# A change to a kernel

A Trainium2 kernel in raw Bass. Each change is traced through the code before it is run; then its result is given, and at the end why.

## The inputs

From the reference program:

~~~python
D_MODEL = 1024
BATCH = 1
SEQ = 1024
DEPTH = 1
DEC_BATCH = 8
DEC_SEQ = 8
PAST_LEN = 4096
PAGE_SIZE = 128
HEAD_DIM = 64
W_A = D_MODEL // 2
W_B = D_MODEL // 4
W_C = D_MODEL // 4
W_MIX = W_A + W_B + W_C
H_A = W_A // HEAD_DIM
KV_A = 2
REP_A = H_A // KV_A
Q_COLS = H_A * HEAD_DIM
KV_COLS = KV_A * HEAD_DIM
L_CMP = 32
SEL_BLOCK = 64
TOP_K = 16
N_LOCAL_FORCED = 2
FORCE_SCORE = 1.0e4
WINDOW = 512
WIN_QBLK = 128
SEL_QBLK = 64
CONV_B = 31
GN_GROUPS = 4
CONV_C = 4
LRU_BLOCKS = 4
LRU_BW = W_C // LRU_BLOCKS
LRU_C = 8.0
NUM_BUCKETS = 32
MAX_DISTANCE = 128
SM_SCALE = HEAD_DIM ** -0.5
EPS = 1e-6
NEG = -1e30
_SIZES = (Q_COLS, KV_COLS, KV_COLS, KV_COLS, KV_COLS, KV_COLS, KV_COLS, 3 * H_A, W_A, 2 * W_B, W_B, W_C, W_C)
D_IN = Q_COLS + 6 * KV_COLS + 3 * H_A + W_A + 3 * W_B + 2 * W_C
kernel_name = 'hymba_nsa_conformer_rglru_step'
~~~

The reference program's inputs, by name, type and shape:

~~~text
x_prompt: float32 [1, 1024, 1024]
x_sample: float32 [8, 8, 1024]
cache_cmp_k: float32 [1, 320, 128, 2, 64]
cache_cmp_v: float32 [1, 320, 128, 2, 64]
cache_sel_k: float32 [1, 320, 128, 2, 64]
cache_sel_v: float32 [1, 320, 128, 2, 64]
cache_win_k: float32 [1, 8, 512, 2, 64]
cache_win_v: float32 [1, 8, 512, 2, 64]
state_conv_b: float32 [1, 8, 30, 256]
state_conv_c: float32 [1, 8, 3, 256]
state_rglru: float32 [1, 8, 256]
page_table: int32 [8, 32]
rel_bias: float32 [32, 8]
g_pre: float32 [1, 1024]
g_post: float32 [1, 1024]
w_in: float32 [1, 1024, 3096]
w_out: float32 [1, 1024, 1024]
w_cmp_k: float32 [1, 32, 64]
w_cmp_v: float32 [1, 32, 64]
conv_b_w: float32 [1, 31, 256]
conv_b_b: float32 [1, 256]
gn_gain: float32 [1, 256]
gn_bias: float32 [1, 256]
w_pw_b: float32 [1, 256, 256]
conv_c_w: float32 [1, 4, 256]
conv_c_b: float32 [1, 256]
w_lru_a: float32 [1, 4, 64, 64]
b_lru_a: float32 [1, 256]
w_lru_x: float32 [1, 4, 64, 64]
b_lru_x: float32 [1, 256]
lru_lambda: float32 [1, 256]
~~~

## The kernel

This version passes the check below. Parts that the changes do not touch are left out, as marked.

~~~python
from contextlib import ExitStack
import numpy as np
import concourse.bass as bass
from concourse import mybir
F32 = mybir.dt.float32
I32 = mybir.dt.int32
ALU = mybir.AluOpType
ACT = mybir.ActivationFunctionType
X = mybir.AxisListType.X
P = 128
D = 1024
T = 1024
NB = 8
DS = 8
S = NB * DS
TOK = T + S
NT = T // P
KD = D // P
HD = 64
G = 2
R = 4
H = G * R
PAST = 4096
PAGE = 128
NPAGE = PAST // PAGE
WIN = 512
L_CMP = 32
SEL = 64
NBLK = PAST // SEL
NCB = PAST // L_CMP
# ... lines 31 to 36 left out
NEG = -1e30
FORCE = 1e4
Q = S
# ... lines 40 to 46 left out
GLU_V, GLU_G, XC, ZB, ZC, QT, KC, VC, KS, VS, KW, VW, ZA = 0, 2, 4, 6, 8, 10, 14, 15, 16, 17, 18, 19, 20
# ... lines 48 to 51 left out
PAR_AT, NPAR = columns(PAR_COLS)
CST_AT, NCST = columns(CST_COLS)
NEAR = 4
# ... lines 55 to 119 left out
    b2, g, t, r = row // Q, row // 32 % G, row // R % DS, row % R
    o = np.zeros((P, 4, 3, P), np.float32)
    for pr in range(4):
# ... lines 123 to 127 left out
def program(nc, dram, outs, scratch):
    with ExitStack() as ctx:
        def sb(name, shape, dt=F32):
            return ctx.enter_context(nc.sbuf_tensor(name, shape, dt))
        def sem(name):
            return ctx.enter_context(nc.semaphore(name))
# ... lines 134 to 142 left out
        FREE = at["proj"] + 6 * TOK
# ... lines 144 to 147 left out
        proj_flat = main("proj")
        proj = proj_flat.rearrange("p (c t) -> p c t", c=NPROJ)
# ... lines 150 to 154 left out
        par = sb("par", [P, NPAR])
# ... lines 156 to 161 left out
        ident = c_("ident")
        pages = sb("pages", [P, NB], I32)
        row16 = sb("row16", [P, NB], I32)
        row8 = sb("row8", [P, NB, 2], I32)
# ... lines 166 to 172 left out
        vcn = sb("vcn", [P, NB, P])
# ... lines 174 to 179 left out
        late = sb("late", [P, 1536])
# ... lines 181 to 191 left out
        def bank(b, n=1):
            return PS[:, 512 * b:512 * (b + n)]
# ... lines 194 to 215 left out
        SEM = {}
# ... lines 217 to 648 left out
        def pe_startup(pe):
            pe.wait_ge(ld_cst, 16)
            def turn(n):
                pe.wait_ge(x_scaled, n + 1)
                rows = P if n < NT else S
                for h in range(2):
                    m = 2 * n + h
                    if m >= 2:
                        pe.wait_ge(xt_done, m - 1)
                    for k in range(4):
                        kk = 4 * h + k
                        last = pe.transpose(bank(6 + m % 2)[:, k * P:k * P + rows], xn[0:rows, n, kk * P:(kk + 1) * P], ident[0:rows, 0:rows])
                    last.then_inc(x_turned, 1)
# ... lines 662 to 766 left out
        def carve(a, n):
            return MAIN[:, a:a + n]
# ... lines 769 to 784 left out
        kd = carve(0, 2 * PAST).rearrange("p (b n) -> p b n", b=2)
        vd = carve(X0, 2 * PAST).rearrange("p (b n) -> p b n", b=2)
        selectors = carve(at["proj"] + 2 * TOK, 4 * 3 * P)
        NEW = PAST
        NEW_W = PAST + 3 * DS
        SN = PAST + 4 * DS + WIN
# ... lines 791 to 800 stand in the diff
        kct = late[:, 0:NB * P]
# ... lines 802 to 809 stand in the diff
        kcb, vc4 = extb_flat[:, 64:128], extb_flat[:, 128:256]
        mc, lc, top8 = extc_flat[:, 0:64], extc_flat[:, 64:128], extc_flat[:, 128:144]
        vn = cwb
        halves = carve(a1 + 8016, 256)
        pair4 = halves.rearrange("p (a n) -> p a n", a=4)
        kcn_flat = kcn[:, :, :].rearrange("p b c -> p (b c)")
# ... lines 816 to 835 stand in the diff
                eng.wait_ge(proj_sb[s], i)
        def pe_natural(pe):
            wait_projections(pe)
            for n in range(9):
                w = P if n < NT else S
# ... lines 841 to 846 left out
        def act_natural(act):
            for n in range(9):
# ... lines 849 to 851 left out
                act.activation(o, i, ACT.Copy).then_inc(SEM["nat_sb"], 1)
        def wait_natural(eng):
            eng.wait_ge(SEM["nat_sb"], 9)
        def sp_natural(sp):
            for k, key in enumerate(("win_k", "win_v")):
                sp.dma_start(outs[11 + 2 * k][0, :, 0:WIN - DS].rearrange("b w g d -> b w (g d)"), dram[key][:, DS:, :]).then_inc(out_done, 16)
            wait_natural(sp)
            for s, o in ((2, 2), (3, 4), (4, 6), (0, 8)):
                sp.dma_start(outs[o][0, 0].rearrange("(n p) g d -> p n (g d)", p=P), nat[:, s, 0:NT, :]).then_inc(SEM["nat_out"], 16)
                sp.dma_start(outs[o + 1][0].rearrange("b t g d -> (b t) (g d)"), nat[0:S, s, 8, :]).then_inc(SEM["nat_out"], 16)
            for s, o in ((5, 10), (1, 12)):
                sp.dma_start(outs[o][0, 0].rearrange("(n p) g d -> p n (g d)", p=P), nat[:, s, NT - WIN // P:NT, :]).then_inc(SEM["nat_out"], 16)
# ... lines 864 to 894 left out
        def act_prompt_values(act):
            posted(act, M_VC)
            act.activation(vct, mail_bank(M_VC)[:, 0:P], ACT.Copy).then_inc(taken[M_VC % 2], 1)
# ... lines 898 to 906 left out
        def dve_prompt_cmp(dve):
            dve.wait_ge(taken[(M_PC + 3) % 2], (M_PC + 3) // 2 + 1)
            rows = sc.rearrange("p (h n) -> p h n", n=32)
# ... lines 910 to 915 left out
            dve.tensor_tensor(rows, rows, spread(mc), ALU.subtract).then_inc(SEM["cmp_max"], 1)
        def dve_prompt_norm(dve):
            rows = sc.rearrange("p (h n) -> p h n", n=32)
# ... lines 919 to 964 left out
        def dve_decode_queries(dve):
# ... lines 966 to 968 left out
            for g in range(G):
                rows = slice(g * HD, (g + 1) * HD)
# ... lines 971 to 997 left out
        def dve_decode_scores(dve):
# ... lines 999 to 1005 left out
            bias = dec_bias[:, 0:NCB].rearrange("p (o n) -> p o n", o=1).to_broadcast([P, 4, P])
# ... lines 1007 to 1011 left out
        def dve_decode_norm(dve):
# ... lines 1013 to 1020 left out
            two = scd.rearrange("p a (n k) -> p a n k", k=2)
# ... lines 1022 to 1074 left out
        STEPS, TILE_STEPS, TILE_PARTS, PARTS = [], {}, {}, []
# ... lines 1076 to 1089 left out
        NS = len(STEPS)
# ... lines 1091 to 1099 left out
        SIDE = []
# ... lines 1101 to 1104 left out
        SIDE = sorted(SIDE, key=lambda x: (x[0], -x[1]))
# ... lines 1106 to 1120 left out
        def act_pairs(act):
# ... lines 1122 to 1128 left out
            def exp(k):
                i, c, br, k0, nk_, kind, r0, heads = STEPS[k]
                for g in range(G):
                    act.wait_ge(SEM["s_max"], 2 * k + g + 1)
                    for h in range(heads):
                        u = c * 8 + (r0 + h) * 2 + g
                        last = act.activation(prob[:, k % 2, g, h * nk_ * P:(h + 1) * nk_ * P], score_set(k, g)[:, h * nk_ * P:(h + 1) * nk_ * P],
                                              ACT.Exp, scale=-1.0, bias=peaks_p[:, i % 2, u:u + 1], accum_out=sums[:, i % 2, u:u + 1])
                    last.then_inc(SEM["p_sb"], 1)
# ... lines 1138 to 1148 left out
        def dve_pairs(dve):
            def peak(k):
                i, c, br, k0, nk_, kind, r0, heads = STEPS[k]
                n = width(k)
                dve.wait_ge(SEM["s_ps"], k + 1)
                for g in range(G):
                    s = score_set(k, g)[:, 0:n]
                    u0 = c * 8 + r0 * 2 + g
                    m = peaks_p[:, i % 2, u0:u0 + 2 * heads - 1:2]
                    h = 1 + g * R + r0
                    if heads == 1 and kind == "near":
                        if n == 512:
                            v = s.rearrange("p (a n) -> p a n", a=2)
                            dve.tensor_tensor_reduce(v, v, diag[:, 0:h + 1:h, :], 1.0, BIG, ALU.add, ALU.min, m).then_inc(SEM["s_max"], 1)
                        else:
                            dve.tensor_tensor(s[:, n - 2 * P:], s[:, n - 2 * P:], diag[:, h, :], ALU.add)
                            dve.drain()
                            dve.tensor_reduce(m, s, X, ALU.min).then_inc(SEM["s_max"], 1)
                    else:
                        v = s.rearrange("p (h n) -> p h n", h=heads)
                        if kind == "near":
                            dve.tensor_tensor(v, v, diag[:, h:h + heads, 2 * P - nk_ * P:], ALU.add)
                            dve.drain()
                        if kind == "edge":
                            dve.tensor_tensor(v, v, c_("winmask").rearrange("p (o n) -> p o n", o=1).to_broadcast([P, heads, P]), ALU.add)
                            dve.drain()
                        dve.tensor_reduce(m, v, X, ALU.min).then_inc(SEM["s_max"], 1)
# ... lines 1176 to 1182 left out
                dve.tensor_copy(oraw[:, i % 2, c, :], bank(6)).then_inc(SEM["o_sb2"], 1)
# ... lines 1184 to 1195 left out
            def weights(i):
                pk, gp, w, top = views(i)
                l = sums[:, i % 2, 0:8 * TILE_PARTS[i]]
                gate = gate_n[:, i, H:3 * H].rearrange("p (b g r) -> p b r g", b=2, g=G)
# ... lines 1200 to 1218 left out
            def side(m):
# ... lines 1220 to 1224 left out
                    dve.tensor_copy(oo[:, i % 2, :], bank(7)).then_inc(SEM["side_sb"], 1)
                else:
                    o = oraw[:, i % 2, c, :]
                    dve.tensor_tensor(o, o, bank(7), ALU.mult).then_inc(SEM["side_sb"], 1)
# ... lines 1229 to 1246 left out
        def pool_pairs(pool):
            pool.wait_ge(SEM["za_silu"], 2)
            added = 0
            for m, (at_, i, kind, c) in enumerate(SIDE):
                if kind == "weight":
                    pool.wait_ge(SEM["side_sb"], m + 1)
# ... lines 1253 to 1256 left out
                    if c == TILE_PARTS[i] - 1:
                        pool.wait_ge(SEM["mixing"], added)
                        z = proj[:, ZA:ZA + R, i * P:(i + 1) * P]
                        pool.tensor_tensor(z, oo[:, i % 2, :].rearrange("p (r q) -> p r q", r=R), z, ALU.mult).then_inc(SEM["oz"], 1)
        def pe_pairs(pe):
# ... lines 1262 to 1265 left out
            def scores(k):
                i, c, br, k0, nk_, kind, r0, heads = STEPS[k]
                if k >= 2:
                    pe.wait_ge(SEM["p_sb"], 2 * (k - 2) + 2)
                for h in range(heads):
                    for g in range(G):
                        rows = slice(g * HD, (g + 1) * HD)
                        last = pe.matmul(score_set(k, g)[:, h * nk_ * P:(h + 1) * nk_ * P], proj[rows, QT + r0 + h, i * P:(i + 1) * P],
                                         proj[rows, (KS, KW)[br], k0 * P:(k0 + nk_) * P], start=True, stop=True)
                last.then_inc(SEM["s_ps"], 1)
            def turn(k):
                for g in range(G):
                    pe.wait_ge(SEM["p_sb"], 2 * k + g + 1)
                    if k >= 1:
                        pe.wait_ge(SEM["t_sb"], 2 * (k - 1) + g + 1)
                    for e in range(width(k) // P):
                        last = pe.transpose(bank(4 + g)[:, e * P:(e + 1) * P], prob[:, k % 2, g, e * P:(e + 1) * P], ident)
                    last.then_inc(SEM["t_ps"], 1)
            def values(k):
                i, c, br, k0, nk_, kind, r0, heads = STEPS[k]
                if r0 == 0 and PART_NO[i, c] > 0:
                    pe.wait_ge(SEM["o_sb2"], PART_NO[i, c])
                for g in range(G):
                    pe.wait_ge(SEM["t_sb"], 2 * k + g + 1)
                for e in range(nk_):
                    for g in range(G):
                        p = probt[:, k % 2, g, 0:width(k)].rearrange("p (h e q) -> p h e q", h=heads, e=nk_)[:, :, e, :]
                        o = bank(6)[g * HD:(g + 1) * HD, r0 * P:(r0 + heads) * P].rearrange("p (h q) -> p h q", h=heads)
                        last = pe.matmul(o, nat[:, br, k0 + e, g * HD:(g + 1) * HD], p, start=(e == 0), stop=(e == nk_ - 1))
                last.then_inc(SEM["pv_ps"], 1)
            def side(m):
                at_, i, kind, c = SIDE[m]
                if m > 0:
                    pe.wait_ge(SEM["side_sb"], m)
# ... lines 1300 to 1312 left out
            for k in range(LAST + 1):
                if 1 <= k <= NS:
                    values(k - 1)
                for m, item in enumerate(SIDE):
                    if item[0] == k:
                        side(m)
                if k < NS:
                    turn(k)
# ... lines 1321 to 1531 stand in the diff
        gpost_s = late[:, D:D + 512]
        xo = carve(X0, 3 * D).rearrange("p (b n) -> p b n", b=3)
        yb = carve(X0 + 3 * D, 2 * D).rearrange("p (b n) -> p b n", b=2)
        junk = carve(X0 + 5 * D, 512)
# ... lines 1536 to 1538 left out
        def x_parts(m, out):
            n, b = OUT[m], m % 3
            if n < NT:
                full = (outs[0][0] if out else dram["x_prompt"])[n * P:(n + 1) * P, :]
                return [(xo[:, b, h * 512:(h + 1) * 512], full[:, h * 512:(h + 1) * 512]) for h in range(2)]
            full = outs[1].rearrange("b t d -> (b t) d") if out else dram["x_sample"]
            return [(xo[S * h:S * (h + 1), b, 0:512], full[:, h * 512:(h + 1) * 512]) for h in range(2)]
# ... lines 1546 to 1558 stand in the diff
                for h, (here, there) in enumerate(x_parts(m, True)):
                    if h < HALVES[m]:
                        sp.wait_ge(SEM["y_out"], DONE[m] + h + 1)
# ... lines 1562 to 1564 left out
                    for here, there in x_parts(m + 3, False):
                        sp.dma_start(here, there).then_inc(xo_ld[m % 3], 16)
            for b in range(3):
# ... lines 1568 to 1574 stand in the diff
                if n < NT:
                    for h in range(2):
                        for k in range(KD):
# ... lines 1578 to 1580 left out
                        if h == 0 and m > 0 and OUT[m - 1] == NT:
                            pe.wait_ge(SEM["y_sq"], DONE[m])
                            for o in range(2):
                                for a in range(2):
# ... lines 1585 to 1597 stand in the diff
                    act.drain()
                    sq = ssq[:, 0:1] if n == NT else ssq[:, 1 + 2 * (m % 2) + h:2 + 2 * (m % 2) + h]
                    act.activation(junk, bank(2 * (m % 2) + h), ACT.Square, accum_out=sq).then_inc(SEM["y_sq"], 1)
                act.wait_ge(SEM["y_ms"], m + 1)
                act.activation(rstd[:, m:m + 1], rstd[:, m:m + 1], ACT.Sqrt).then_inc(SEM["y_rt"], 1)
        def dve_output(dve):
            dve.wait_ge(SEM["ld_gp"], 48)
            for m, n in enumerate(OUT):
# ... lines 1606 to 1615 left out
                else:
                    one, two = ssq[:, 1 + 2 * (m % 2):2 + 2 * (m % 2)], ssq[:, 2 + 2 * (m % 2):3 + 2 * (m % 2)]
# ... lines 1618 to 1621 left out
                    dve.scalar_tensor_tensor(root, two, 1.0 / D, root, ALU.mult, ALU.add).then_inc(SEM["y_ms"], 1)
# ... lines 1623 to 1826 left out
def lay_out(i):
# ... lines 1828 to 1845 left out
    rows = np.concatenate([pair(0, r) for r in range(R)] + [np.arange(512, 1024)])
# ... lines 1847 to 1849 left out
    def blocks(w):
        o = np.zeros((P, 2, P), np.float32)
        for c in range(2):
            for h in range(2):
                o[h * HD:(h + 1) * HD, c, h * HD:(h + 1) * HD] = w[2 * c + h]
        return o.reshape(P, -1)
    par = dict(g_pre=i["g_pre"][0].reshape(KD, P).T, conv_b_b=per_channel(i["conv_b_b"][0]),
# ... lines 1857 to 1862 left out
    return {
# ... lines 1864 to 1872 left out
        "w_out": k_major(w_out[rows]),
        "g_post": i["g_post"],
        "rel_bias": i["rel_bias"],
        "pages": np.repeat(i["page_table"].T, PAGE // L_CMP, 0),
        "w_cmp_k": i["w_cmp_k"].reshape(1, -1), "w_cmp_v": i["w_cmp_v"].reshape(1, -1),
# ... lines 1878 to 1884 stand in the diff
_WIN_P, _WIN_S = (1, 1, WIN, G, HD), (1, NB, WIN, G, HD)
_OUTS = [(1, T, D), (NB, DS, D)] + [_KV_P, _KV_S] * 4 + [_WIN_P, _WIN_S] * 2 \
    + [(1, 1, CB_W - 1, 256), (1, NB, CB_W - 1, 256), (1, 1, CC_W - 1, 256), (1, NB, CC_W - 1, 256), (1, 1, 256), (1, NB, 256)]
def kernel(**inputs):
# ... lines 1889 to 1891 left out
    arrays, dram = {}, {}
    for name, a in lay_out({k: np.asarray(v) for k, v in inputs.items()}).items():
        a = np.ascontiguousarray(a)
        arrays[f"in_{name}_dram"] = a
        dram[name] = nc.dram_tensor(f"in_{name}_dram", a.shape, mybir.dt.from_np(a.dtype), kind="ExternalInput").ap()
# ... lines 1897 to 1902 left out
~~~

## The check

Each version is built for the chip and then run in the instruction-level simulator with its race detector on. The run must end, and the outputs must be finite and agree with the reference within bounds. A version can fail by a data race, a semaphore race, a deadlock, NaN or inf, wrong values, a read of memory that it has not written, or a refusal by the build. The simulator fills memory that was never written with NaN and refuses most reads of bytes that still belong to an earlier tile.

## Change 1, to the kernel above

~~~diff
--- before.py
+++ after.py
@@ -791,10 +791,7 @@
         sd = carve(X0 + 8192, SN)
         a2 = X0 + 8192 + SN
         ptd2 = carve(a2, 2 * 512).rearrange("p (b n) -> p b n", b=2)
-        qcur = carve(a2 + 1024, P)
-        pcur = carve(a2 + 1152, P)
-        kncur = carve(a2 + 1280, 2 * 2 * DS).rearrange("p (b k t) -> p b k t", b=2, k=2)
-        assert a2 + 1280 + 4 * DS <= FREE
+        assert a2 + 1024 <= FREE
         ktc = proj_flat[:, QT * TOK:QT * TOK + 2 * 1024].rearrange("p (a b n) -> p a b n", a=2, b=2)
         kw_d = diag[:, 0:4, :].rearrange("p h c -> p (h c)").rearrange("p (b n) -> p b n", b=2)
         vw_d = diag[:, 4:8, :].rearrange("p h c -> p (h c)").rearrange("p (b n) -> p b n", b=2)
@@ -802,8 +799,6 @@
         scd = late[:, NB * P:NB * P + 4 * P].rearrange("p (a n) -> p a n", a=4)
         extb_flat = ext_b[:, :, :, :].rearrange("p c b t -> p (c b t)")
         extc_flat = ext_c[:, :, :, :].rearrange("p c b t -> p (c b t)")
-        vccur = late[:, NB * P:NB * P + 2 * P]
-        vncur = late[:, NB * P + 2 * P:NB * P + 4 * P]
         ptd = extb_flat[:, 0:4 * P]
         gtmp = extb_flat[:, 512:512 + 12 * H].rearrange("p (a h) -> p a h", h=H)
         kcs = extb_flat[:, 0:64].rearrange("p (k n) -> p k n", k=2)
@@ -816,20 +811,21 @@
         qbd = kcn_flat[:, 0:NB * Q].rearrange("p (b q) -> p b q", b=NB)
         vnt = kcn_flat[:, NB * Q:NB * Q + NB * 2 * DS]
         mask2 = kcn_flat[:, 640:768]
-        osb = kcn_flat[:, 768:896]
+        osb, osb1 = kcn_flat[:, 768:896], kcn_flat[:, 896:960]
         gd = sb("gd", [P, 4, 3])
         sm = sb("sm", [P, 48])
+        sms = [sm[:, :], proj_flat[:, (QT + 3) * TOK:(QT + 3) * TOK + 48]]
         topk = kcn_flat[:, 896:968]
         names = """bc_done nat_ps nat_sb nat_out kc_ready vb_ready cmp_max cmp_exp cmp_p cmp_pt_ps cmp_pt kct_sb
             qbd_ready dc_sub dc_exp dc_pair dc_p ld_sel topk_done vnt_ready za_silu
             s_ps s_max p_sb t_ps t_sb pv_ps side_ps side_sb o_sb2 stat_gap stat_exp w_ready mixing oz
-            cur_ready cur_values kt_ps kt_sb dpair kused vused wkused wvused sd_ps sd_used mx_d ex_d dp_ps o_d o_sb ot_ps
+            kt_ps kt_sb dpair kused vused wkused wvused sd_ps sn_ps sd_used mx_sel mx_win ex_d dp_ps o_d o_sb ot_ps
             ld_gp ld_wo y_ps y_sq y_ms y_rt y_gain y_fold y_out""".split()
         for n in names:
             assert n not in SEM
             SEM[n] = sem(n)
-        kd_ld, vd_ld, kw_ld, vw_ld, dp_sb, dv = [[sem(f"{n}{b}") for b in range(2)] for n in
-                                                               "kd_ld vd_ld kw_ld vw_ld dp_sb dv".split()]
+        kw_ld, vw_ld, dp_sb, dv = [[sem(f"{n}{b}") for b in range(2)] for n in "kw_ld vw_ld dp_sb dv".split()]
+        kd_ld, vd_ld = [[sem(f"{n}{b}") for b in range(4)] for n in "kd_ld vd_ld".split()]
         xo_ld, y_st = [sem(f"xo_ld{b}") for b in range(3)], [sem(f"y_st{b}") for b in range(3)]
         def wait_projections(eng, i=NPROJ // 2):
             for s in range(2):
@@ -1321,211 +1317,293 @@
                 if k + 2 < NS:
                     scores(k + 2)
         NC = PAST // 512
-        def pool_keys(pool, pr):
+        ROUNDS = 5
+        QUARTERS = [(b2, g, 32 * (2 * b2 + g)) for b2 in range(2) for g in range(G)]
+        def k_no(r, c):
+            return r * (NC + 1) + c
+        def p_no(p, c):
+            return p * (NC + 2) + c
+        def p_par(p, c):
+            return p * ((NC + 2) // 2) + c // 2
+        def after(r, c):
+            return (r, c + 1) if c < NC else (r + 1, 0)
+        def keys_bank(b2):
+            return bank(b2)
+        def turned_bank(c):
+            return bank(2 + c % 2)
+        def scores_bank(r, c):
+            return bank(4 + k_no(r, c) % 2)
+        def gather(p):
+            o = bank(6 + p % 2)
+            return o[:, 0:HD], o[:, HD:2 * HD], o[:, 2 * HD:3 * HD], o[:, 3 * HD:3 * HD + P], o[:, 3 * HD + P:3 * HD + P + 2 * DS]
+        EXPS = [(0, 512), (512, 1024), (1024, 2048), (2048, 3072), (3072, PAST + DS), (NEW_W, SN)]
+        EXP_SLOT = {0: 1, 1: 2, 3: 3, 5: 4, 7: 5}
+        EXP_OF = [1, 2, 3, 3, 4, 4, 5, 5, 6, 6]
+        def pool_keys(pool, pr, h):
             for b2 in range(2):
-                pool.indirect_dma_start(kd[:, b2, :], None, dram["sel_k"],
-                                        bass.IndirectOffsetOnAxis(row16[:, 2 * pr + b2:2 * pr + b2 + 1], 0)).then_inc(kd_ld[b2], 16)
-        def pool_values(pool, pr):
+                pool.indirect_dma_start(kd[:, b2, h * 2048:(h + 1) * 2048], None, dram["sel_k"],
+                                        bass.IndirectOffsetOnAxis(row8[:, 2 * pr + b2, h:h + 1], 0)).then_inc(kd_ld[2 * h + b2], 16)
+        def pool_values(pool, pr, h):
             for b2 in range(2):
-                pool.indirect_dma_start(vd[:, b2, :], None, dram["sel_v"],
-                                        bass.IndirectOffsetOnAxis(row16[:, 2 * pr + b2:2 * pr + b2 + 1], 0)).then_inc(vd_ld[b2], 16)
+                pool.indirect_dma_start(vd[:, b2, h * 2048:(h + 1) * 2048], None, dram["sel_v"],
+                                        bass.IndirectOffsetOnAxis(row8[:, 2 * pr + b2, h:h + 1], 0)).then_inc(vd_ld[2 * h + b2], 16)
         def pool_first_keys(pool):
             pool.wait_ge(taken[M_MASK % 2], M_MASK // 2 + 1)
             pool.wait_ge(SEM["cmp_pt_ps"], 1)
             pool.wait_ge(so_out, 16 * N_SO)
             pool.wait_ge(k_compressed, 2)
-            pool_keys(pool, 0)
+            for h in range(2):
+                pool_keys(pool, 0, h)
         def pool_decode(pool):
             pool.wait_ge(SEM["oz"], NT)
             pool.wait_ge(SEM["nat_out"], 16 * N_NAT)
-            pool_values(pool, 0)
-            for pr in range(1, 4):
-                pool.wait_ge(SEM["kused"], pr)
-                pool_keys(pool, pr)
-                pool.wait_ge(SEM["vused"], pr)
-                pool_values(pool, pr)
+            for h in range(2):
+                pool_values(pool, 0, h)
+            for rnd in range(4):
+                for h in range(2):
+                    if rnd < 3:
+                        pool.wait_ge(SEM["kused"], 2 * rnd + h + 1)
+                        pool_keys(pool, rnd + 1, h)
+                    if rnd >= 1:
+                        pool.wait_ge(SEM["vused"], 2 * (rnd - 1) + h + 1)
+                        pool_values(pool, rnd, h)
         def sp_decode(sp):
-            for pr in range(4):
-                for src, dst, ld, used in ((dram["win_k"], kw_d, kw_ld, "wkused"), (dram["win_v"], vw_d, vw_ld, "wvused")):
-                    if pr == 0:
-                        sp.wait_ge(SEM["oz"], NT)
-                    else:
-                        sp.wait_ge(SEM[used], pr + 1)
-                    for b2 in range(2):
-                        sp.dma_start(dst[:, b2, :], src[2 * pr + b2].rearrange("(p j) c -> p (j c)", p=P)).then_inc(ld[b2], 16)
-        PIECES = 4
-        def turned(eng, c, pr):
-            par = c % 2
-            eng.wait_ge(SEM["dp_ps"], pr * (NC + 2) + (c + 1))
-            if c >= 2:
-                eng.wait_ge(dv[par], pr * ((NC + 2) // 2) + c // 2)
-            rows, n = (P, 512) if c <= NC else (2 * DS, 2 * P)
-            o, i = ptd2[0:rows, par, 0:n], bank(4 + par)[0:rows, 0:n]
-            (eng.activation(o, i, ACT.Copy) if par == 0 else eng.tensor_copy(o, i)).then_inc(dp_sb[par], 1)
+            def window(pr, src, dst, ld):
+                for b2 in range(2):
+                    sp.dma_start(dst[:, b2, :], dram[src][2 * pr + b2].rearrange("(p j) c -> p (j c)", p=P)).then_inc(ld[b2], 16)
+            sp.wait_ge(SEM["oz"], NT)
+            window(0, "win_k", kw_d, kw_ld)
+            window(0, "win_v", vw_d, vw_ld)
+            for rnd in range(4):
+                if rnd < 3:
+                    sp.wait_ge(SEM["wkused"], rnd + 1)
+                    window(rnd + 1, "win_k", kw_d, kw_ld)
+                if rnd >= 1:
+                    sp.wait_ge(SEM["wvused"], rnd)
+                    window(rnd, "win_v", vw_d, vw_ld)
+        def turned(eng, p, c):
+            eng.wait_ge(SEM["dp_ps"], p_no(p, c) + 1)
+            n = p_par(p, c)
+            if n >= 1:
+                eng.wait_ge(dv[c % 2], n)
+            rows, w = (P, 512) if c <= NC else (2 * DS, 2 * P)
+            o, i = ptd2[0:rows, c % 2, 0:w], turned_bank(c)[0:rows, 0:w]
+            (eng.activation(o, i, ACT.Copy) if c % 2 == 0 else eng.tensor_copy(o, i)).then_inc(dp_sb[c % 2], 1)
         def act_decode(act):
-            act.wait_ge(SEM["dpair"], 1)
-            with act.Fori(0, 4) as pr:
-                act.wait_ge(SEM["wkused"], pr + 1)
-                act.activation(qcur, kcn_flat[:, bass.ds(pr * 2 * Q, 2 * Q)], ACT.Copy)
-                new = proj[:, KS:KW + 1:2, bass.ds(pr * 2 * DS + T, 2 * DS)]
-                act.activation(kncur, new.rearrange("p k (b t) -> p b k t", b=2), ACT.Copy)
-                act.drain().then_inc(SEM["cur_ready"], 1)
+            def keys(r, c):
+                act.wait_ge(SEM["kt_ps"], k_no(r, c) + 1)
+                if k_no(r, c) >= 2:
+                    act.wait_ge(SEM["sd_ps"], k_no(r, c) - 1)
+                act.activation(ktc[:, k_no(r, c) % 2].rearrange("p b n -> p (b n)"), bank(0, 2), ACT.Copy).then_inc(SEM["kt_sb"], 1)
+            def exp(p, n):
+                sm = sms[p % 2]
+                a, b = EXPS[n]
+                if n == 0:
+                    act.wait_ge(SEM["mx_sel"], p + 1)
+                if n == 5:
+                    act.wait_ge(SEM["mx_win"], p + 1)
+                act.activation(sd[:, a:b], sd[:, a:b], ACT.Exp, bias=sm[:, 40:41] if n < 5 else sm[:, 41:42],
+                               accum_out=sm[:, 28 + n:29 + n] if n < 5 else sm[:, 43:44]).then_inc(SEM["ex_d"], 1)
+            keys(0, 0)
+            act.wait_ge(SEM["oz"], NT)
+            for rnd in range(ROUNDS):
+                r, p = rnd, rnd - 1
                 for c in range(NC + 1):
-                    act.wait_ge(SEM["kt_ps"], pr * (NC + 1) + (c + 1))
-                    if c >= 2:
-                        act.wait_ge(SEM["sd_ps"], pr * (NC + 1) + (c - 1))
-                    act.activation(ktc[:, c % 2].rearrange("p b n -> p (b n)"), bank(2 + 2 * (c % 2), 2), ACT.Copy).then_inc(SEM["kt_sb"], 1)
-                act.wait_ge(SEM["wvused"], pr + 1)
-                act.activation(pcur, ptd[:, bass.ds(pr * P, P)], ACT.Copy)
-                act.activation(vccur, vcn_flat[:, bass.ds(pr * 2 * P, 2 * P)], ACT.Copy)
-                act.activation(vncur[0:2 * DS, :], vn[0:2 * DS, bass.ds(pr * 2 * P, 2 * P)], ACT.Copy).then_inc(SEM["cur_values"], 1)
-                act.wait_ge(SEM["mx_d"], pr + 1)
-                for n in range(PIECES):
-                    if n >= 2:
-                        turned(act, 2 * (n - 2), pr)
-                    a, b = n * PAST // PIECES, (n + 1) * PAST // PIECES + (DS if n == PIECES - 1 else 0)
-                    act.activation(sd[:, a:b], sd[:, a:b], ACT.Exp, bias=sm[:, 40:41], accum_out=sm[:, 28 + n:29 + n]).then_inc(SEM["ex_d"], 1)
-                act.activation(sd[:, NEW_W:], sd[:, NEW_W:], ACT.Exp, bias=sm[:, 41:42], accum_out=sm[:, 43:44]).then_inc(SEM["ex_d"], 1)
-                for c in range(2 * (PIECES - 2), NC + 2, 2):
-                    turned(act, c, pr)
+                    if p >= 0 and c in EXP_SLOT:
+                        exp(p, EXP_SLOT[c])
+                    if p >= 0 and c % 2 == 0:
+                        turned(act, p, c)
+                    if c == NC and r < 4:
+                        exp(r, 0)
+                    if after(r, c)[0] < 4:
+                        keys(*after(r, c))
         def dve_decode(dve):
-            dve.memset(sd[:, NEW + DS:NEW_W], 0.0)
-            dve.drain().then_inc(SEM["dpair"], 1)
             near = dec_bias[:, NCB:NCB + L_CMP * NEAR].rearrange("p (j e) -> p j e", e=NEAR)
             new = dec_bias[:, NCB + L_CMP * NEAR:NCB + L_CMP * NEAR + DS]
             win = dec_bias[:, NBIAS - WIN:]
-            peaks = sm[:, 16:16 + NC + 3]
-            with dve.Fori(0, 4) as pr:
+            def mask(r):
                 dve.tensor_copy(mask2.rearrange("p (n k) -> p n k", k=2),
-                                halves[:, bass.ds(pr * NBLK, NBLK)].rearrange("p (n o) -> p n o", o=1).to_broadcast([P, NBLK, 2]))
-                dve.drain()
-                for c in range(NC + 1):
-                    dve.wait_ge(SEM["sd_ps"], pr * (NC + 1) + (c + 1))
-                    s = bank(c % 2)
-                    if c < NC:
-                        v = s.rearrange("p (j k) -> p j k", j=4)
-                        e = v[:, :, P - NEAR:]
-                        dve.tensor_tensor(e, e, near[:, 4 * c:4 * c + 4, :], ALU.add)
-                        dve.drain()
-                        m = mask2.rearrange("p (o k) -> p o k", o=1).to_broadcast([P, 4, P])
-                        dve.tensor_tensor_reduce(sd[:, c * 512:(c + 1) * 512].rearrange("p (j k) -> p j k", j=4), v, m, 1.0, NEG,
-                                                 ALU.add, ALU.max, peaks[:, c:c + 1]).then_inc(SEM["sd_used"], 1)
-                    else:
-                        two = sd[:, NEW:NEW + 4 * DS].rearrange("p (k t) -> p k t", t=DS)[:, 0:4:3, :]
-                        dve.tensor_tensor(two, bank(7)[:, 0:2 * DS].rearrange("p (k t) -> p k t", k=2),
-                                          new.rearrange("p (o t) -> p o t", o=1).to_broadcast([P, 2, DS]), ALU.add)
-                        dve.tensor_tensor_reduce(sd[:, NEW_W + DS:], s, win, 1.0, NEG, ALU.add, ALU.max, peaks[:, NC + 2:NC + 3])
-                        dve.drain()
-                        dve.tensor_reduce(peaks[:, NC:NC + 2], two, X, ALU.max)
-                dve.drain()
-                dve.tensor_reduce(sm[:, 40:41], peaks[:, 0:NC + 1], X, ALU.max, negate=True)
-                dve.tensor_reduce(sm[:, 41:42], peaks[:, NC + 1:], X, ALU.max, negate=True)
-                dve.drain().then_inc(SEM["mx_d"], 1)
-                for c in range(1, NC + 2, 2):
-                    turned(dve, c, pr)
-                dve.tensor_reduce(sm[:, 42:43], sm[:, 28:28 + PIECES], X, ALU.add)
+                                halves[:, r * NBLK:(r + 1) * NBLK].rearrange("p (n o) -> p n o", o=1).to_broadcast([P, NBLK, 2]))
+                dve.drain()
+            def peak(r, c):
+                peaks = sms[r % 2][:, 16:16 + NC + 3]
+                dve.wait_ge(SEM["sd_ps"], k_no(r, c) + 1)
+                if r >= 1:
+                    dve.wait_ge(SEM["dp_ps"], p_no(r - 1, c) + 1)
+                s = scores_bank(r, c)
+                if c < NC:
+                    v = s.rearrange("p (j k) -> p j k", j=4)
+                    e = v[:, :, P - NEAR:]
+                    dve.tensor_tensor(e, e, near[:, 4 * c:4 * c + 4, :], ALU.add)
+                    dve.drain()
+                    m = mask2.rearrange("p (o k) -> p o k", o=1).to_broadcast([P, 4, P])
+                    dve.tensor_tensor_reduce(sd[:, c * 512:(c + 1) * 512].rearrange("p (j k) -> p j k", j=4), v, m, 1.0, NEG,
+                                             ALU.add, ALU.max, peaks[:, c:c + 1]).then_inc(SEM["sd_used"], 1)
+                else:
+                    dve.tensor_tensor_reduce(sd[:, NEW_W + DS:], s, win, 1.0, NEG, ALU.add, ALU.max, peaks[:, NC + 2:NC + 3]).then_inc(SEM["sd_used"], 1)
+                    dve.drain()
+                    dve.tensor_reduce(sms[r % 2][:, 41:42], peaks[:, NC + 1:], X, ALU.max, negate=True).then_inc(SEM["mx_win"], 1)
+            def new_tokens(r):
+                peaks = sms[r % 2][:, 16:16 + NC + 3]
+                dve.wait_ge(SEM["sn_ps"], r + 1)
+                if r >= 1:
+                    dve.wait_ge(SEM["dp_ps"], p_no(r - 1, NC + 1) + 1)
+                two = sd[:, NEW:NEW + 4 * DS].rearrange("p (k t) -> p k t", t=DS)[:, 0:4:3, :]
+                dve.tensor_tensor(two, gather(r)[4].rearrange("p (k t) -> p k t", k=2),
+                                  new.rearrange("p (o t) -> p o t", o=1).to_broadcast([P, 2, DS]), ALU.add)
+                dve.drain()
+                dve.tensor_reduce(peaks[:, NC:NC + 2], two, X, ALU.max)
+                dve.drain()
+                dve.tensor_reduce(sms[r % 2][:, 40:41], peaks[:, 0:NC + 1], X, ALU.max, negate=True).then_inc(SEM["mx_sel"], 1)
+            def finish(p):
+                sm = sms[p % 2]
+                pages, window, blocks = gather(p)[0:3]
+                dve.wait_ge(SEM["ex_d"], 6 * (p + 1))
+                dve.tensor_reduce(sm[:, 42:43], sm[:, 28:33], X, ALU.add)
                 dve.drain()
                 dve.reciprocal(sm[:, 42:44], sm[:, 42:44])
                 dve.drain()
-                dve.tensor_tensor(sm[:, 44:46], sm[:, 42:44], gd[:, bass.ds(pr, 1), 1:3].rearrange("p o b -> p (o b)"), ALU.mult)
-                dve.drain()
-                dve.wait_ge(SEM["o_d"], pr + 1)
-                dve.tensor_scalar(osb, bank(7)[:, P:2 * P], sm[:, 45:46], None, ALU.mult)
-                dve.drain()
-                dve.scalar_tensor_tensor(osb, bank(6)[:, 0:P], sm[:, 44:45], osb, ALU.mult, ALU.add)
-                dve.drain()
-                dve.tensor_tensor(osb, osb, bank(6)[:, P:2 * P], ALU.add).then_inc(SEM["o_sb"], 1)
-                dve.wait_ge(SEM["ot_ps"], pr + 1)
+                dve.tensor_tensor(sm[:, 44:46], sm[:, 42:44], gd[:, p, 1:3], ALU.mult)
+                dve.drain()
+                dve.wait_ge(SEM["o_d"], p + 1)
+                dve.tensor_scalar(osb1, window, sm[:, 45:46], None, ALU.mult)
+                dve.drain()
+                dve.scalar_tensor_tensor(osb1, pages, sm[:, 44:45], osb1, ALU.mult, ALU.add)
+                dve.drain()
+                dve.tensor_tensor(osb.rearrange("p (k d) -> p k d", k=2), osb1.rearrange("p (o d) -> p o d", o=1).to_broadcast([P, 2, HD]),
+                                  blocks.rearrange("p (o d) -> p o d", o=1).to_broadcast([P, 2, HD]), ALU.add).then_inc(SEM["o_sb"], 1)
+            def gate(p):
+                dve.wait_ge(SEM["ot_ps"], p + 1)
                 for g in range(G):
                     rows = slice(g * HD, (g + 1) * HD)
-                    o = bank(6)[rows, 2 * P:3 * P].rearrange("p (b g t r) -> p g r b t", b=2, g=G, r=R)[:, g]
-                    z = proj[rows, ZA:ZA + R, bass.ds(pr * 2 * DS + T, 2 * DS)].rearrange("p r (b t) -> p r b t", b=2)
-                    dve.tensor_tensor(z, o, z, ALU.mult)
-                dve.drain().then_inc(SEM["dpair"], 1)
+                    o = gather(p)[3][rows].rearrange("p (b g t r) -> p g r b t", b=2, g=G, r=R)[:, g]
+                    z = proj[rows, ZA:ZA + R, p * 2 * DS + T:(p + 1) * 2 * DS + T].rearrange("p r (b t) -> p r b t", b=2)
+                    last = dve.tensor_tensor(z, o, z, ALU.mult)
+                last.then_inc(SEM["dpair"], 1)
+            dve.wait_ge(SEM["oz"], NT)
+            dve.memset(sd[:, NEW + DS:NEW_W], 0.0)
+            for rnd in range(ROUNDS):
+                r, p = rnd, rnd - 1
+                if r < 4:
+                    mask(r)
+                for c in range(NC + 1):
+                    if p >= 0 and c % 2 == 1:
+                        turned(dve, p, c)
+                    if c == NC:
+                        if r < 4:
+                            new_tokens(r)
+                        if p >= 0:
+                            turned(dve, p, NC + 1)
+                    if c == 0 and p >= 1:
+                        finish(p - 1)
+                    if c == 3 and p >= 1:
+                        gate(p - 1)
+                    if r < 4:
+                        peak(r, c)
+            finish(3)
+            gate(3)
         def pe_decode(pe):
-            pe.wait_ge(SEM["oz"], NT)
-            pe.drain().then_inc(SEM["wkused"], 1)
-            pe.drain().then_inc(SEM["wvused"], 1)
-            with pe.Fori(0, 4) as pr:
-                def turn(c):
-                    if c == 0 or c == NC:
-                        for b2 in range(2):
-                            pe.wait_ge((kd_ld if c == 0 else kw_ld)[b2], pr * 16 + 16)
-                    if c >= 2:
-                        pe.wait_ge(SEM["kt_sb"], pr * (NC + 1) + (c - 1))
+            def keys(r, c):
+                if c in (0, NC // 2, NC):
                     for b2 in range(2):
-                        src = kd[:, b2, c * 512:(c + 1) * 512] if c < NC else kw_d[:, b2, :]
-                        for j in range(4):
-                            last = pe.transpose(bank(2 + 2 * (c % 2) + b2)[:, j * P:(j + 1) * P], src[:, j * P:(j + 1) * P], ident)
-                    last.then_inc(SEM["kt_ps"], 1)
-                def scores(c):
-                    if 2 <= c:
-                        pe.wait_ge(SEM["sd_used"], pr * NC + (c - 1))
-                    pe.wait_ge(SEM["kt_sb"], pr * (NC + 1) + (c + 1))
+                        pe.wait_ge(kw_ld[b2], 16 * r + 16) if c == NC else pe.wait_ge(kd_ld[2 * (c // (NC // 2)) + b2], 16 * r + 16)
+                if k_no(r, c) >= 1:
+                    pe.wait_ge(SEM["kt_sb"], k_no(r, c))
+                for b2 in range(2):
+                    src = kd[:, b2, c * 512:(c + 1) * 512] if c < NC else kw_d[:, b2, :]
+                    for j in range(4):
+                        last = pe.transpose(keys_bank(b2)[:, j * P:(j + 1) * P], src[:, j * P:(j + 1) * P], ident)
+                last.then_inc(SEM["kt_ps"], 1)
+                if c in (NC // 2 - 1, NC - 1):
+                    pe.drain().then_inc(SEM["kused"], 1)
+                if c == NC:
+                    pe.drain().then_inc(SEM["wkused"], 1)
+            def scores(r, c):
+                if c == NC - 1:
+                    for b2, g, q in QUARTERS:
+                        last = pe.matmul(gather(r)[4][q:q + 32, :], qbd[:, 2 * r + b2, 32 * g:32 * (g + 1)],
+                                         proj[:, KS:KW + 1:2, (2 * r + b2) * DS + T:(2 * r + b2 + 1) * DS + T], start=True, stop=True)
+                    last.then_inc(SEM["sn_ps"], 1)
+                if k_no(r, c) >= 2:
+                    pe.wait_ge(SEM["sd_used"], k_no(r, c) - 1)
+                pe.wait_ge(SEM["kt_sb"], k_no(r, c) + 1)
+                for b2, g, q in QUARTERS:
+                    last = pe.matmul(scores_bank(r, c)[q:q + 32, :], qbd[:, 2 * r + b2, 32 * g:32 * (g + 1)], ktc[:, k_no(r, c) % 2, b2, :], start=True, stop=True)
+                last.then_inc(SEM["sd_ps"], 1)
+            def turn(p, c):
+                n = p_par(p, c)
+                if n >= 1:
+                    pe.wait_ge(dp_sb[c % 2], n)
+                pe.wait_ge(SEM["ex_d"], 6 * p + EXP_OF[c])
+                if c <= NC:
+                    a = c * 512 if c < NC else NEW_W + DS
+                    for j in range(4):
+                        last = pe.transpose(turned_bank(c)[:, j * P:(j + 1) * P], sd[:, a + j * P:a + (j + 1) * P], ident)
+                else:
+                    for k in range(2):
+                        last = pe.transpose(turned_bank(c)[0:2 * DS, k * P:(k + 1) * P], sd[:, NEW + 2 * DS * k:NEW + 2 * DS * (k + 1)], ident)
+                last.then_inc(SEM["dp_ps"], 1)
+            def blocks(p):
+                pe.wait_ge(SEM["mx_sel"], p + 1)
+                if p >= 2:
+                    pe.wait_ge(SEM["dpair"], p - 1)
+                for b2, g, q in QUARTERS:
+                    pe.matmul(gather(p)[2][q:q + 32, :], ptd[:, p * P + q:p * P + q + 32], vcn[:, 2 * p + b2, g * HD:(g + 1) * HD], start=True, stop=True)
+            def values(p, c):
+                pe.wait_ge(dp_sb[c % 2], p_par(p, c) + 1)
+                if c in (0, NC // 2, NC):
                     for b2 in range(2):
-                        last = pe.matmul(bank(c % 2)[Q * b2:Q * (b2 + 1), :], qcur[:, Q * b2:Q * (b2 + 1)], ktc[:, c % 2, b2, :], start=True, stop=True)
-                    last.then_inc(SEM["sd_ps"], 1)
-                turn(0)
-                turn(1)
-                pe.wait_ge(SEM["cur_ready"], pr + 1)
+                        pe.wait_ge(vw_ld[b2], 16 * p + 16) if c == NC else pe.wait_ge(vd_ld[2 * (c // (NC // 2)) + b2], 16 * p + 16)
+                if c <= NC:
+                    for j in range(4):
+                        for b2, g, q in QUARTERS:
+                            v = vd[:, b2, (4 * c + j) * P:(4 * c + j + 1) * P] if c < NC else vw_d[:, b2, j * P:(j + 1) * P]
+                            last = pe.matmul(gather(p)[0 if c < NC else 1][q:q + 32, :], ptd2[:, c % 2, j * P + q:j * P + q + 32], v[:, g * HD:(g + 1) * HD],
+                                             start=(c in (0, NC) and j == 0), stop=False)
+                    last.then_inc(dv[c % 2], 1)
+                if c in (NC // 2 - 1, NC - 1):
+                    pe.drain().then_inc(SEM["vused"], 1)
+                if c == NC:
+                    pe.drain().then_inc(SEM["wvused"], 1)
+            def new_values(p, k):
+                c = NC + 1
+                pe.wait_ge(dp_sb[c % 2], p_par(p, c) + 1)
+                for b2, g, q in QUARTERS:
+                    last = pe.matmul(gather(p)[k][q:q + 32, :], ptd2[0:2 * DS, c % 2, k * P + q:k * P + q + 32],
+                                     vn[0:2 * DS, (2 * p + b2) * P + g * HD:(2 * p + b2) * P + (g + 1) * HD], start=False, stop=True)
+                if k == 1:
+                    last.then_inc(dv[c % 2], 1)
+                    pe.drain().then_inc(SEM["o_d"], 1)
+            def result(p):
+                pe.wait_ge(SEM["o_sb"], p + 1)
+                pe.transpose(gather(p)[3], osb, ident).then_inc(SEM["ot_ps"], 1)
+            pe.wait_ge(SEM["p_sb"], 2 * NS)
+            pe.wait_ge(SEM["t_sb"], 2 * NS)
+            pe.wait_ge(SEM["side_sb"], len(SIDE))
+            pe.wait_ge(SEM["o_sb2"], len(PARTS))
+            keys(0, 0)
+            for rnd in range(ROUNDS):
+                r, p = rnd, rnd - 1
                 for c in range(NC + 1):
-                    if c == NC:
-                        for b2 in range(2):
-                            pe.matmul(bank(7)[Q * b2:Q * (b2 + 1), 0:2 * DS], qcur[:, Q * b2:Q * (b2 + 1)], kncur[:, b2].rearrange("p k t -> p (k t)"), start=True, stop=True)
-                    scores(c)
-                    if c + 2 <= NC:
-                        turn(c + 2)
-                    if c == NC - 2:
-                        pe.drain().then_inc(SEM["kused"], 1)
-                pe.drain().then_inc(SEM["wkused"], 1)
-                def turn_p(c):
-                    if c >= 2:
-                        pe.wait_ge(dp_sb[c % 2], pr * ((NC + 2) // 2) + c // 2)
-                    if c <= NC:
-                        if c % 2 == 0:
-                            pe.wait_ge(SEM["ex_d"], pr * (PIECES + 1) + (c // 2 + 1))
-                        a = c * 512 if c < NC else NEW_W + DS
-                        for j in range(4):
-                            last = pe.transpose(bank(4 + c % 2)[:, j * P:(j + 1) * P], sd[:, a + j * P:a + (j + 1) * P], ident)
-                    else:
-                        for k in range(2):
-                            last = pe.transpose(bank(4 + c % 2)[0:2 * DS, k * P:(k + 1) * P], sd[:, NEW + 2 * DS * k:NEW + 2 * DS * (k + 1)], ident)
-                    last.then_inc(SEM["dp_ps"], 1)
-                selected = lambda b2: bank(6)[Q * b2:Q * (b2 + 1), 0:P]
-                window = lambda b2: bank(7)[Q * b2:Q * (b2 + 1), P:2 * P]
-                def values(c):
-                    pe.wait_ge(dp_sb[c % 2], pr * ((NC + 2) // 2) + (c // 2 + 1))
-                    if c in (0, NC):
-                        for b2 in range(2):
-                            pe.wait_ge((vd_ld if c == 0 else vw_ld)[b2], pr * 16 + 16)
-                    if c <= NC:
-                        for j in range(4):
-                            for b2 in range(2):
-                                o = selected(b2) if c < NC else window(b2)
-                                v = (vd[:, b2, c * 512:(c + 1) * 512] if c < NC else vw_d[:, b2, :])[:, j * P:(j + 1) * P]
-                                last = pe.matmul(o, ptd2[:, c % 2, j * P + Q * b2:j * P + Q * (b2 + 1)], v, start=(c in (0, NC) and j == 0), stop=False)
-                    else:
-                        for k, o in enumerate((selected, window)):
-                            for b2 in range(2):
-                                last = pe.matmul(o(b2), ptd2[0:2 * DS, c % 2, k * P + Q * b2:k * P + Q * (b2 + 1)],
-                                                 vncur[0:2 * DS, b2 * P:(b2 + 1) * P], start=False, stop=True)
-                    last.then_inc(dv[c % 2], 1)
-                pe.wait_ge(SEM["cur_values"], pr + 1)
-                for b2 in range(2):
-                    pe.matmul(bank(6)[Q * b2:Q * (b2 + 1), P:2 * P], pcur[:, Q * b2:Q * (b2 + 1)],
-                              vccur[:, b2 * P:(b2 + 1) * P], start=True, stop=True)
-                turn_p(0)
-                for c in range(NC + 2):
-                    if c <= NC:
-                        turn_p(c + 1)
-                    values(c)
-                    if c == NC - 1:
-                        pe.drain().then_inc(SEM["vused"], 1)
-                pe.drain().then_inc(SEM["wvused"], 1)
-                pe.drain().then_inc(SEM["o_d"], 1)
-                pe.wait_ge(SEM["o_sb"], pr + 1)
-                pe.transpose(bank(6)[:, 2 * P:3 * P], osb, ident).then_inc(SEM["ot_ps"], 1)
-        vcn_flat = vcn[:, :, :].rearrange("p b c -> p (b c)")
+                    if p >= 0:
+                        turn(p, c)
+                    if c == NC and p >= 0:
+                        turn(p, NC + 1)
+                    if after(r, c)[0] < 4:
+                        keys(*after(r, c))
+                    if c == 2 and p >= 1:
+                        result(p - 1)
+                    if r < 4:
+                        scores(r, c)
+                    if p >= 0:
+                        if c == 0:
+                            blocks(p)
+                        if c == NC:
+                            new_values(p, 0)
+                        values(p, c)
+                        if c == NC:
+                            new_values(p, 1)
+            result(3)
         MIX = [ZA, ZA + 1, ZA + 2, ZA + 3, ZB, ZB + 1, ZC, ZC + 1]
         wo = carve(0, KD * D).rearrange("p (k n) -> p k n", k=KD)
         gpost = late[:, 0:D]
@@ -1546,13 +1624,12 @@
         def sp_output(sp):
             sp.wait_ge(SEM["oz"], NT)
             sp.dma_start(gpost, dram["g_post"].to_broadcast([P, D])).then_inc(SEM["ld_gp"], 16)
-            sp.wait_ge(SEM["kused"], 4)
+            sp.wait_ge(SEM["kused"], 8)
             sp.dma_start(wo, dram["w_out"]).then_inc(SEM["ld_wo"], 16)
-            sp.wait_ge(SEM["vused"], 4)
+            sp.wait_ge(SEM["vused"], 8)
             for m in range(3):
                 for here, there in x_parts(m, False):
                     sp.dma_start(here, there).then_inc(xo_ld[m], 16)
-            sp.wait_ge(SEM["wvused"], 5)
             for h in range(2):
                 sp.dma_start(gpost_s[S * h:S * (h + 1), :], dram["g_post"][:, h * 512:(h + 1) * 512].to_broadcast([S, 512])).then_inc(SEM["ld_gp"], 16)
             for m in range(9):
@@ -1568,7 +1645,6 @@
                 sp.wait_ge(y_st[b], 96)
         def pe_output(pe):
             pe.wait_ge(SEM["ld_wo"], 16)
-            pe.wait_ge(SEM["dpair"], 5)
             for m, n in enumerate(OUT):
                 if m >= 2:
                     pe.wait_ge(SEM["y_gain"], DONE[m - 1])
@@ -1585,13 +1661,14 @@
                                     last = pe.matmul(bank(4)[S * o:S * (o + 1), 0:1], ident[:, S * a:S * (a + 1)], ssq[:, 0:1], start=(a == 0), stop=(a == 1))
                             last.then_inc(SEM["y_fold"], 1)
                 else:
+                    pe.wait_ge(SEM["dpair"], 4)
                     for k in range(KD):
                         for h in range(2):
                             last = pe.matmul(bank(2 * (m % 2))[S * h:S * (h + 1), :], proj[:, MIX[k], T:TOK], wo[:, k, h * 512:(h + 1) * 512],
                                              start=(k == 0), stop=(k == KD - 1))
                     last.then_inc(SEM["y_ps"], 1)
         def act_output(act):
-            act.wait_ge(SEM["vused"], 4)
+            act.wait_ge(SEM["vused"], 8)
             for m, n in enumerate(OUT):
                 for h in range(HALVES[m]):
                     act.wait_ge(SEM["y_ps"], DONE[m] + h + 1)
@@ -1878,7 +1955,7 @@
         "state_conv_b": i["state_conv_b"][0], "state_conv_c": i["state_conv_c"].reshape(NB * 3, 256),
         "state_rglru": i["state_rglru"][0],
         "cmp_k": pool(i["cache_cmp_k"], 16), "cmp_v": pool(i["cache_cmp_v"], 16),
-        "sel_k": pool(i["cache_sel_k"], 32), "sel_v": pool(i["cache_sel_v"], 32),
+        "sel_k": pool(i["cache_sel_k"], 16), "sel_v": pool(i["cache_sel_v"], 16),
         "win_k": i["cache_win_k"][0].reshape(NB, WIN, G * HD), "win_v": i["cache_win_v"][0].reshape(NB, WIN, G * HD),
     }
 _KV_P, _KV_S = (1, 1, T, G, HD), (1, NB, DS, G, HD)
~~~

### Trace

1. Hunks in order.
- Layout: drops `qcur`, `pcur`, `kncur`, `vccur`, `vncur`. Adds `osb1` at `kcn_flat[:, 896:960]` and `sms`, whose second member is `proj_flat` from (QT+3)·TOK, 48 columns.
- Semaphores: out go `cur_ready`, `cur_values`, `mx_d`; in come `sn_ps`, `mx_sel`, `mx_win`. `kd_ld` and `vd_ld` grow to four each.
- Decode: the `Fori` loops become five Python rounds, scoring pair r while pair p=r-1 is turned and multiplied. Banks are 0-1 keys, 2-3 turned, 4-5 scores, 6-7 gather. Matmuls go by 32-row quarters.
- Output: `kused` and `vused` thresholds become 8, the `wvused` 5 wait goes, and `dpair` 4 moves to the sample tile.
- Inputs: `sel_k` and `sel_v` are pooled by 16, read through `row8`.

2. Gathers. A `kd` half is 2048 columns = 16 tokens × 128, matching `pool(...,16)`. `row8` is [P, NB, 2], giving [P,1] per half. Its construction is left out; `cmp_k` is also pooled by 16. `kd_ld[2 * h + b2]` is written; PE waits `2 * (c // (NC // 2)) + b2`: c=0 gives 0,1, c=4 gives 2,3, at 16r+16. Reload for r+1 follows `kused` 2r+h+1, posted by a drain after c=3 and c=7. Only one DMA per semaphore is in flight.

3. Can the pool queue stall? Round 1: kused 3 (keys(1,3), PE slot c=2), vused 1 (c=3), kused 4 (c=6), vused 2 (c=7). All come from PE work needing data already queued. Round 3 waits vused 5 and 6, from values(2,·). On SP, rnd=1 waits wkused 2, then wvused 1; `vw_d` for pair 0 was loaded at the start. Neither queue closes a cycle.

4. Key chain, k_no=9r+c. PE `keys` waits kt_sb ≥ k_no, so ACT has emptied banks 0-1. ACT waits sd_ps ≥ k_no-1, so the `ktc` slot is free. `scores` waits sd_used ≥ k_no-1. Does DVE post nine per round? Eight in c<NC plus one at c=NC, so yes; k_no=9 waits for 8, peak(0,7), the previous user of bank 5. k_no=35 waits 34. Correct.

5. Turned chain. Each parity has five entries per pair: 0,2,4,6,8 and 1,3,5,7,9. `turn` waits dp_sb ≥ 5p+c//2, `turned` waits dv at that number, `values` waits one more. `new_values(p,1)` supplies the odd fifth; `new_values(p,0)` posts none, so c=9 is counted once. `turn(p,9)` waits dp_sb[1] ≥ 5p+4, met in slot 7.

6. Exponentials: turn waits 6p+EXP_OF[c]. exp(p,0) is posted in ACT's slot 8 of the earlier round, and 1,2,3,4,5 in slots 0,1,3,5,7. Turns 1,2,4,6,8 need 2,3,4,5,6: each is posted before its slot or in the slot ahead. EXP_OF[9]=6 holds too. Coverage: 0-512-1024-2048-3072-4104 and NEW_W to SN, leaving the 16 zero columns intact.

7. Does peak(r,c) overwrite `sd` before pair p is turned? It waits dp_ps ≥ 10p+c+1; `new_tokens` waits 10p+10. That turn sits in PE slot 8 ahead of scores(r,8). DVE slot 8: new_tokens(r) needs sn_ps from slot 7, then turned(p,9), then peak(r,8). PE's `new_values(p,0)` waits only for turned(p,9). ACT's exp(r,0) needs mx_sel, which depends on nothing later in ACT's queue. No deadlock.

8. Statistics. Pair r writes `sms[r % 2]` from peak(r,0); finish(r-2) comes earlier in DVE's slot 0. ACT still reads pair r-1's biases in the other set. Do columns collide? Peaks 16-26, sums 28-32 and 43, maxima 40-41, results 42-45. `mx_sel` reduces peaks 0..8 and `mx_win` 9..10, both after writes and drains. `sms[1]` starts at (QT+3)·TOK; `ktc` ends at QT·TOK+2048, below it. Prompt queries there are dead after PE's last pair scores.

9. Banks 6-7. Does the new-token matmul of pair r (slot 7) meet DVE still reading pair r-2? `scores(r,6)` waited sd_used 9r+5, posted by peak(r,4), which follows gate(r-2) in slot 3 on strict FIFO DVE. Ordered. `blocks(p)` waits mx_sel p+1, after the read of the new scores, and dpair p-1. result(r-2) writes the bank not used by p.

10. Accumulation bits: per the Trainium skill's PSUM page, first_mm clears the bank in the written quadrants. In each quadrant, blocks is finished first, pages starts at c=0, and pages gets its final `new_values(p, 0)` before values(p,8) starts the window. No open group is cleared, and finished data stays.

11. Quarter algebra: q=32(2·b2+g) is row b·64+g·32+t·4+r. `ptd`, `ptd2`, `qbd` and `vn` slices follow it. Output width is 64 per g; `osb` duplicates it, so after transposing, partitions g·64+d hold both, and `gate` picks column g. Column tiles at 0/32/64/96 agree with the TensorE page. gather(p) uses 64·3+128+16=336 columns, inside 512. The new-token matmul has a [128,2,8] moving operand and a [32,16] output: sixteen elements each; whether the builder wants equal rank is not settled by the printed lines.

12. Start of decode. PE lost its `oz` wait. It waits p_sb, t_sb, side_sb and o_sb2 to their totals, covering banks 0-7. ACT writes `ktc` slot 0 before its own `oz` wait, but after kt_ps 1, so pair queries have been read. `sd` and `ptd2` writes follow `oz`. Direct reads of `qbd`, `ptd`, `vcn`, `vn` concern earlier data; the writers are left out, and ACT and DVE progress is covered by those waits.

13. End and `osb`. finish(p) rewrites `osb` after gate(p-1) waited ot_ps. `osb1` overlays `topk`, whose decode-selection use precedes pairs. `wo` needs kused 8 = 2·4; the vd region needs vused 8. `ld_wo` also carries `oz` through SP. `gpost_s` needed the old wvused wait for `vncur`, which is gone. Banks 0-3 are free: scores(3,8) waited kt_sb 36, and both turned copies were awaited. Sample reads wait dpair 4, one per gate.

14. Weighing: no printed line yields a fault. The riskiest new access is the slot-7 new-token matmul into bank 6+r%2, closed by `pe.wait_ge(SEM["sd_used"], k_no(r, c) - 1)` in slot 6. Remaining doubt sits in operand rank acceptance, 96-based outputs, and hidden uses of `vcn_flat` or reused names. The forecast is a pass.

Verdict before the run: it passes the check (chance of passing: 77 in 100).

### Result

The version passed the check.

## Why change 1 passed

A near version failed with a semaphore race:

~~~text
SemaphoreRace: PE (I-6959) waits for semaphore $229 kd_ld0 >= 16, which can be met by Pool (I-378) (incremented it to 16) and also by Pool (I-384) (incremented it to 32): on hardware the wait may pass after either.
~~~

From that version to this one (the hunks that bear on the fault; 2 others are left out):

~~~diff
--- before.py
+++ after.py
@@ -825,6 +825,6 @@
             assert n not in SEM
             SEM[n] = sem(n)
-        kd_ld, vd_ld, kw_ld, vw_ld, dp_sb, dv = [[sem(f"{n}{b}") for b in range(2)] for n in
-                                                               "kd_ld vd_ld kw_ld vw_ld dp_sb dv".split()]
+        kw_ld, vw_ld, dp_sb, dv = [[sem(f"{n}{b}") for b in range(2)] for n in "kw_ld vw_ld dp_sb dv".split()]
+        kd_ld, vd_ld = [[sem(f"{n}{b}") for b in range(4)] for n in "kd_ld vd_ld".split()]
         xo_ld, y_st = [sem(f"xo_ld{b}") for b in range(3)], [sem(f"y_st{b}") for b in range(3)]
         def wait_projections(eng, i=NPROJ // 2):
@@ -1343,9 +1343,9 @@
             for b2 in range(2):
                 pool.indirect_dma_start(kd[:, b2, h * 2048:(h + 1) * 2048], None, dram["sel_k"],
-                                        bass.IndirectOffsetOnAxis(row8[:, 2 * pr + b2, h:h + 1], 0)).then_inc(kd_ld[b2], 16)
+                                        bass.IndirectOffsetOnAxis(row8[:, 2 * pr + b2, h:h + 1], 0)).then_inc(kd_ld[2 * h + b2], 16)
         def pool_values(pool, pr, h):
             for b2 in range(2):
                 pool.indirect_dma_start(vd[:, b2, h * 2048:(h + 1) * 2048], None, dram["sel_v"],
-                                        bass.IndirectOffsetOnAxis(row8[:, 2 * pr + b2, h:h + 1], 0)).then_inc(vd_ld[b2], 16)
+                                        bass.IndirectOffsetOnAxis(row8[:, 2 * pr + b2, h:h + 1], 0)).then_inc(vd_ld[2 * h + b2], 16)
         def pool_first_keys(pool):
             pool.wait_ge(taken[M_MASK % 2], M_MASK // 2 + 1)
@@ -1507,5 +1507,5 @@
                 if c in (0, NC // 2, NC):
                     for b2 in range(2):
-                        pe.wait_ge(kw_ld[b2], 16 * r + 16) if c == NC else pe.wait_ge(kd_ld[b2], 32 * r + 16 * (c // (NC // 2)) + 16)
+                        pe.wait_ge(kw_ld[b2], 16 * r + 16) if c == NC else pe.wait_ge(kd_ld[2 * (c // (NC // 2)) + b2], 16 * r + 16)
                 if k_no(r, c) >= 1:
                     pe.wait_ge(SEM["kt_sb"], k_no(r, c))
@@ -1554,5 +1554,5 @@
                 if c in (0, NC // 2, NC):
                     for b2 in range(2):
-                        pe.wait_ge(vw_ld[b2], 16 * p + 16) if c == NC else pe.wait_ge(vd_ld[b2], 32 * p + 16 * (c // (NC // 2)) + 16)
+                        pe.wait_ge(vw_ld[b2], 16 * p + 16) if c == NC else pe.wait_ge(vd_ld[2 * (c // (NC // 2)) + b2], 16 * p + 16)
                 if c <= NC:
                     for j in range(4):
~~~

The easiest place to break is the load of a pair in two halves. `pool_first_keys` issues both halves with no wait between them, so two transfers per `b2` are in flight. The passing line `.then_inc(kd_ld[2 * h + b2], 16)` gives each half its own count, and PE waits `kd_ld[2 * (c // (NC // 2)) + b2], 16 * r + 16`. That semaphore's next increment belongs to pair r+1, whose gather waits `SEM["kused"], 2 * rnd + h + 1`, posted by a PE drain after the half's last transposes. `vd_ld` follows the same scheme with `vused`.

The near version incremented `kd_ld[b2]` from both halves and waited `32 * r + 16 * (c // (NC // 2)) + 16`. Its message names `kd_ld0 >= 16`, met by Pool I-378 or by I-384; these are likely the two halves for b2=0 of pair 0. The message shows the checker's rule at work: a wait must not be open to an increment that it did not count and that is ordered neither after the wait nor after the increments it counted. The Trainium skill's page on DMA gives the chip side: engines finish independently, so two transfers sharing a semaphore can fill each other's count, and one semaphore per in-flight slot is needed. The V half of the near fault was not reported separately.

The trace in hindsight. The forecast was right. Step 2 decided it: it matched each half to its semaphore, gave the threshold 16r+16, tied the reload to `kused` 2r+h+1, and concluded that one DMA per semaphore is in flight. Step 3 followed the V reloads to vused 1, 2, 5 and 6. Step 10 closed the other fragile point, with `new_values(p, 0)` ending the pages group before the window's start. Step 2's building of `row8`, step 12's earlier writers and step 13's statement on `topk` rested on left-out lines. The result settles the doubts on operand rank, outputs at 96 and hidden uses for this build and simulator.

To carry over. When one load is split into parts issued without a wait between them, check that each part that is waited for on its own increments its own semaphore, and that the part's next increment is ordered after the consumer's wait on that semaphore or after the increments which that wait counts.
